# A change to a kernel

A Trainium2 kernel in raw Bass. Each change is traced through the code before it is run; then its result is given, and at the end why.

## The inputs

From the reference program:

~~~python
D_MODEL = 1024
BATCH = 1
SEQ = 256
DEPTH = 1
HEAD_DIM = 64
N_DIFF_HEADS = D_MODEL // HEAD_DIM // 2
DIFF_QK_DIM = HEAD_DIM // 2
N_DIL_HEADS = D_MODEL // HEAD_DIM // 2
N_HEADS_TOTAL = N_DIFF_HEADS + N_DIL_HEADS
MIX_WIDTH = N_HEADS_TOTAL * HEAD_DIM
DIL_PATTERNS = ((128, 1), (512, 4), (2048, 16))
Q_BLOCK = 128
N_EXPERTS = 32
TOP_K = 4
D_FF = D_MODEL
SWIGLU_LIMIT = 7.0
SWIGLU_ALPHA = 1.702
MOE_BLOCK = 256
NORM_EPS = 1e-5
DIFF_Q_COLS = N_DIFF_HEADS * 2 * DIFF_QK_DIM
DIFF_K_COLS = N_DIFF_HEADS * 2 * DIFF_QK_DIM
DIFF_V_COLS = N_DIFF_HEADS * HEAD_DIM
DIL_Q_COLS = N_DIL_HEADS * HEAD_DIM
DIL_K_COLS = N_DIL_HEADS * HEAD_DIM
DIL_V_COLS = N_DIL_HEADS * HEAD_DIM
IN_COLS = DIFF_Q_COLS + DIFF_K_COLS + DIFF_V_COLS + DIL_Q_COLS + DIL_K_COLS + DIL_V_COLS
kernel_name = "hybrid_diffattn_dilated_moe_block"
_drawn_inputs = setup_inputs
def setup_inputs(seed: int = 0) -> dict:
    key = jax.random.key(seed)
    ks = jax.random.split(key, 18)
    f32 = jnp.float32
    nrm = lambda k, shape, scale: jax.random.normal(k, shape, f32) * scale
    return {
        "x": nrm(ks[0], (BATCH, SEQ, D_MODEL), 1.0),
        "attn_norm_w": 1.0 + nrm(ks[1], (DEPTH, D_MODEL), 0.02),
        "w_in": nrm(ks[2], (DEPTH, D_MODEL, IN_COLS), D_MODEL ** -0.5),
        "diff_lambda_q1": nrm(ks[3], (DEPTH, DIFF_QK_DIM), 0.1),
        "diff_lambda_k1": nrm(ks[4], (DEPTH, DIFF_QK_DIM), 0.1),
        "diff_lambda_q2": nrm(ks[5], (DEPTH, DIFF_QK_DIM), 0.1),
        "diff_lambda_k2": nrm(ks[6], (DEPTH, DIFF_QK_DIM), 0.1),
        "diff_subln_w": 1.0 + nrm(ks[7], (DEPTH, HEAD_DIM), 0.02),
        "w_out": nrm(ks[8], (DEPTH, MIX_WIDTH, D_MODEL), MIX_WIDTH ** -0.5),
        "ffn_norm_w": 1.0 + nrm(ks[9], (DEPTH, D_MODEL), 0.02),
        "router_w": nrm(ks[10], (DEPTH, D_MODEL, N_EXPERTS), D_MODEL ** -0.5),
        "router_b": nrm(ks[11], (DEPTH, N_EXPERTS), 0.01),
        "w_gate_up": nrm(ks[12], (DEPTH, N_EXPERTS, D_MODEL, 2 * D_FF), D_MODEL ** -0.5),
        "b_gate_up": nrm(ks[13], (DEPTH, N_EXPERTS, 2 * D_FF), 0.01),
        "w_down": nrm(ks[14], (DEPTH, N_EXPERTS, D_FF, D_MODEL), D_FF ** -0.5),
        "b_down": nrm(ks[15], (DEPTH, N_EXPERTS, D_MODEL), 0.01),
        "final_norm_w": 1.0 + nrm(ks[16], (D_MODEL,), 0.02),
    }
def setup_inputs(seed=0):
    import zlib
    import numpy as np
    out = dict(_drawn_inputs(seed))
    spreads = {}
    factors = {'b_gate_up': 8.0, 'b_down': 8.0, 'final_norm_w': 2.858}
    for name, (base, spread) in spreads.items():
        noise = np.random.default_rng([zlib.crc32(name.encode()), seed]).standard_normal(out[name].shape)
        drawn = base * np.exp(spread * noise) if base else spread * noise
        out[name] = __import__('jax').numpy.asarray(drawn.astype(out[name].dtype))
    for name, factor in factors.items():
        out[name] = (out[name] * factor).astype(out[name].dtype)
    return out
~~~

## The kernel

This version passes the check below. Parts that the changes do not touch are left out, as marked.

~~~python
import numpy as np
import concourse.bass as bass
from concourse import mybir
from concourse.alu_op_type import AluOpType as ALU
from contextlib import ExitStack
F32 = mybir.dt.float32
I32 = mybir.dt.int32
U32 = mybir.dt.uint32
BF16 = mybir.dt.bfloat16
ACT = mybir.ActivationFunctionType
AX = mybir.AxisListType
P = 128
T, D = 256, 1024
TT = T // P
KT = D // P
HD = 64
NH = 8
DK = HD // 2
EPS = 1e-5
LAM_INIT = 0.8 - 0.6
NE, TOPK, FF = 32, 4, 1024
LIMIT, ALPHA = 7.0, 1.702
CAP = 64
PAIRS = NE // 2
ROUNDS = T // CAP
SLOPES = [2.0 ** (-8.0 * (i + 1) / (2 * NH)) for i in range(2 * NH)]
FAR = 1e30
# ... lines 28 to 33 stand in the diff
              w_gate_up, b_gate_up, w_down, b_down, final_norm_w, out):
    ctx = ExitStack()
    with ctx:
        def sb(name, shape, dt=F32):
            return ctx.enter_context(nc.sbuf_tensor(name, shape, dt))
        def sem(name):
            return ctx.enter_context(nc.semaphore(name))
        gu_ring = sb("gu_ring", [P, 2 * GUN, WS])
        dn_ring = sb("dn_ring", [P, 2 * DNN, WS])
        xres = sb("xres", [P, TT, D])
        mixed = sb("mixed", [P, 2 * WS + 2048 + 7424])
        hmix = mixed[:, 2 * WS:2 * WS + 2048].rearrange("p (a d) -> p a d", a=TT)
        shared = mixed[:, 2 * WS + 2048:2 * WS + 2048 + 7424]
        dn_odd = mixed[:, 0:4 * WS].rearrange("p (s c) -> p s c", s=4)
        dn_whole = [dn_ring[:, :, :], dn_odd]
        dn_slot = [dn_ring[:, 0:2, :], dn_ring[:, 2:4, :], dn_odd[:, 0:2, :], dn_odd[:, 2:4, :]]
        posm = sb("posm", [P, TT, 2 + NE * ROUNDS + 2])
        gates = sb("gates", [P, TT, NE + 1])
        ident = sb("ident", [P, P])
        iota = sb("iota", [P, CAP])
# ... lines 54 to 60 stand in the diff
        qkT = gu_ring[:, 13:15, :].rearrange("p s (m t) -> p (s m) t", t=T)
        vS = gu_ring[:, 15, :].rearrange("p (a c) -> p a c", a=TT)
        NB = 2 * FF + D
        dn_flat = dn_ring[:, :, :].rearrange("p s c -> p (s c)")
        bias_rows, bias_rest = dn_flat[:, 0:NB], dn_flat[:, 2 * WS:2 * WS + NB]
        def part(a, n):
            return shared[:, a:a + n]
        mixT = part(0, 2048).rearrange("p (k t) -> p k t", k=KT)
        x1T = [part(3584, 1024).rearrange("p (k t) -> p k t", k=KT)] * TT
        scores = [part(2048 + 768 * i, 768).rearrange("p (m j) -> p m j", m=2) for i in range(2)]
        probs = [part(3584 + 384 * i, 384) for i in range(2)]
        probsT = [part(4352, 384), part(2048 + 768 + 384, 384)]
        dist_diff = part(4736, 384)
        dist_dil = part(5120, 384)
        mult = part(5504, 384)
# ... lines 76 to 83 left out
        prm_rows = part(3584, P)[0:16, :]
        dist_int = part(4352, 384).bitcast(I32)
        mod_int = part(3584 + P, 384).bitcast(I32)
        sel_k = part(2048, 128).bitcast(BF16).rearrange("p (a k e) -> p a k e", a=TT, k=TOPK)
        selg_k = part(2304, 256).rearrange("p (a k e) -> p a k e", a=TT, k=TOPK)
        chosen = part(2560, TT * NE).rearrange("p (a e) -> p a e", a=TT)
        logits = part(2624, TT * NE).rearrange("p (a e) -> p a e", a=TT)
        slot0 = part(2688, TT * NE).rearrange("p (a e) -> p a e", a=TT)
        logitsT = part(3072, T)
        iota_1 = part(2848, CAP)
        iota_e = part(2752, NE)
        top_v = part(2784, 16).rearrange("p (a k) -> p a k", a=TT)
        top_i = part(2800, 16).bitcast(U32).rearrange("p (a k) -> p a k", a=TT)
        top_f = part(2816, 16).rearrange("p (a k) -> p a k", a=TT)
        top_e = part(2832, 16).rearrange("p (a k) -> p a k", a=TT)
# ... lines 99 to 104 stand in the diff
        selg = part(5504, 256).rearrange("p (a e n) -> p a e n", a=TT, e=2)
        bias_sel = [part(5760 + CAP // 2 * i, CAP // 2).bitcast(BF16) for i in range(2)]
        expert_of = part(5824, NE + 1)
        psum = ctx.enter_context(nc.psum_tensor("psum", [P, 8, 512], F32))
        bank = [psum[:, i, :] for i in range(8)]
        x_in = [sem(f"x_in{i}") for i in range(TT)]
        prm_in = sem("prm_in")
        small_in = sem("small_in")
        bias_in = sem("bias_in")
        rw_in = sem("rw_in")
        ffn_in = sem("ffn_in")
        w_in_first = [sem(f"w_in_first{i}") for i in range(2)]
# ... lines 117 to 123 stand in the diff
        dn_in = [sem(f"dn_in{i}") for i in range(4)]
        fw_in = sem("fw_in")
        gu_tail = [sem(f"gu_tail{i}") for i in range(6)]
        dn_tail = [sem(f"dn_tail{i}") for i in range(5)]
        gate_done = sem("gate_done")
        actT_rest = sem("actT_rest")
        actT_rest_done = sem("actT_rest_done")
        out_done = sem("out_done")
        pool_step = sem("pool_step")
        tables = sem("tables")
        tri_made = sem("tri_made")
        filler_made = sem("filler_made")
        dve_step = sem("dve_step")
        sq_done = sem("sq_done")
        weighted = sem("weighted")
# ... lines 139 to 199 left out
        gu_used = sem("gu_used")
        dn_used = sem("dn_used")
# ... lines 202 to 224 left out
        def _(sp):
            xv = x.rearrange(tok, p=P)
            for a in range(TT):
                sp.dma_start(xres[:, a, :], xv[:, a, :]).then_inc(x_in[a], 16)
            w_in_v = w_in.rearrange("o (k p) c -> p (o k) c", p=P)
            for k in range(2):
                sp.dma_start(gu_ring[:, 0, D * k:D * (k + 1)], w_in_v[:, k, 0:D]).then_inc(w_in_first[k], 16)
            for g in range(3):
                if g == 1:
                    for q in range(3):
                        rows = bias_rows[NE * q:NE * (q + 1), :]
                        sp.dma_start(rows[:, 0:2 * FF], b_gate_up[0, :, :]).then_inc(bias_in, 16)
                        sp.dma_start(rows[:, 2 * FF:NB], b_down[0, :, :]).then_inc(bias_in, 16)
                    for i, v in enumerate((lq1, lk1, lq2, lk2)):
                        sp.dma_start(lam_rows[:, i, :], v.broadcast_to([P, DK])).then_inc(small_in, 16)
                    sp.dma_start(rb[:, :], router_b.broadcast_to([P, NE])).then_inc(small_in, 16)
                for q in range(g == 0, 4):
                    s = 4 * g + q
                    sp.dma_start(gu_ring[:, s, :].rearrange("p (k c) -> p k c", k=2),
# ... lines 244 to 260 stand in the diff
                             dn_v[:, bass.ds(e, 1), q, :]).then_inc(dn_in[slot], 16)
            for s in range(GUN):
                if s == 2:
                    load_dn(1, 1, 0)
                    sp.wait_ge(bias_split, 1)
                    for q in range(4):
                        sp.dma_start(dn_ring[:, q, :].rearrange("p (k c) -> p k c", k=2),
                                     w_out_v[:, 2 * q:2 * q + 2, :]).then_inc(w_out_in[q], 16)
                if s < 6:
                    sp.wait_ge((dqk_used, eq_used, ev_used)[s // 2], 2 * (s % 2) + 2)
                elif s == 6:
                    sp.wait_ge(ev_used, 4)
                    sp.wait_ge(scores_done, NH)
                if s < 7:
                    load_gu(s // 4, s // 4, s % 4)
            sp.wait_ge(mixT_done, NH // 2)
            sp.dma_start(dn_odd[:, 2, :], dn_v[:, 1, 1, 0:WS]).then_inc(dn_in[3], 16)
            sp.wait_ge(scores_done, 2 * NH)
            sp.dma_start(gu_ring[:, 14, :], gu_v[:, 1, 3, 0:WS]).then_inc(gu_in[7], 16)
# ... lines 280 to 283 left out
            sp.dma_start(gu_ring[:, 15, :], gu_v[:, 1, 3, WS:2 * WS]).then_inc(gu_in[7], 16)
            sp.wait_ge(w_out_used, 9)
            sp.dma_start(dn_ring[:, 2, :], dn_v[:, 0, 1, 0:WS]).then_inc(dn_in[1], 16)
            sp.wait_ge(x1_done, 2 * TT)
            sp.dma_start(dn_ring[:, 3, :], dn_v[:, 0, 1, WS:2 * WS]).then_inc(dn_in[1], 16)
            sp.dma_start(dn_odd[:, 3, :], dn_v[:, 1, 1, WS:2 * WS]).then_inc(dn_in[3], 16)
            def gu(e, chunks=range(4)):
                for q in chunks:
                    sp.wait_ge(gu_used, GUN * (e // 2 - 1) + (4 * (e % 2) + q + 1) + EXTRA)
                    load_gu(e, e % 2, q)
            def dn(e):
                for q in range(DNN):
                    sp.wait_ge(dn_used, 2 * (e - 2) + q + 1)
                    load_dn(e, e % 2, q)
            def gu_part(e, k, value):
                sp.wait_ge(gu_used, value)
                sp.dma_start(gu_ring[:, k, :], gu_v[:, e, k // 2, WS * (k % 2):WS * (k % 2 + 1)]).then_inc(gu_in[k // 2], 16)
            sp.wait_ge(half_row_used, 1)
            sp.dma_start(gu_ring[:, 0, 0:FF], gu_v[:, 2, 0, 0:FF]).then_inc(gu_in[0], 16)
            sp.wait_ge(gu_used, 1)
            sp.dma_start(gu_ring[:, 0, FF:WS], gu_v[:, 2, 0, FF:WS]).then_inc(gu_in[0], 16)
            for k in range(1, 6):
                gu_part(2, k, k + 1)
            sp.wait_ge(gu_used, 7)
            load_gu(2, 0, 3)
            sp.wait_ge(rounds_ready, 1)
            more = sp.value_load(more_rounds[0:1, 0:1], min_val=0, max_val=ROUNDS - 1)
            gu(3)
            dn(2)
            dn(3)
            gu(4)
            dn(4)
            gu(5)
            dn(5)
# ... lines 318 to 324 stand in the diff
                    load_dn(e + half, half, q)
            def load_dn_wide(j, e, half):
# ... lines 327 to 338 stand in the diff
                    load_gu(e + half, half, q)
            j = more * PAIRS + (PAIRS - 2)
            for half in range(2):
                load_gu_late(j, NE - 4, half)
                load_dn_both(j, NE - 4, half)
            j = more * PAIRS + (PAIRS - 1)
# ... lines 345 to 351 stand in the diff
            sp.wait_ge(gu_used, j * GUN + EXTRA)
            for b in range(2):
                for q in range(2):
                    sp.dma_start(gu_ring[:, 14 + q, FF * b:FF * (b + 1)], last4[:, 2 + q, FF * b:FF * (b + 1)])\
                        .then_inc(gu_tail[2 + 2 * b + q], 16)
            sp.wait_ge(dn_used, j * (2 * DNN))
            sp.dma_start(dn_odd[:, 0, :], dn_v[:, NE - 1, 0, 0:WS]).then_inc(dn_tail[0], 16)
            sp.dma_start(dn_odd[:, 2, :], dn_v[:, NE - 1, 1, 0:WS]).then_inc(dn_tail[2], 16)
            sp.dma_start(dn_odd[:, 1, :], dn_v[:, NE - 1, 0, WS:2 * WS]).then_inc(dn_tail[1], 16)
            sp.dma_start(dn_odd[:, 3, 0:D], dn_v[:, NE - 1, 1, WS:WS + D]).then_inc(dn_tail[3], 16)
            sp.dma_start(dn_odd[:, 3, D:WS], dn_v[:, NE - 1, 1, WS + D:2 * WS]).then_inc(dn_tail[4], 16)
            sp.wait_ge(gu_used, j * GUN + EXTRA + 1)
            sp.dma_start(gu_ring[:, 0, 0:D], final_norm_w.rearrange("(a d) -> a d", a=1).broadcast_to([P, D]))\
                .then_inc(fw_in, 16)
# ... lines 366 to 419 left out
        def _(act):
            act.dma_start(prm_rows[0:8, :], attn_norm_w.rearrange("o (k p) -> (o k) p", p=P)).then_inc(prm_in, 16)
            act.dma_start(prm_rows[8:16, :], ffn_norm_w.rearrange("o (k p) -> (o k) p", p=P)).then_inc(prm_in, 16)
            def squares(a):
                return nc.scalar.activation(hmix[:, a, :], xres[:, a, :], ACT.Square, accum_out=st[:, a:a + 1])
            def x1_squares(a):
                b = (6, 2)[a]
                return nc.scalar.activation(psum[:, b:b + 2, :], xres[:, a, :].rearrange("p (c n) -> p c n", c=2), ACT.Square,
# ... lines 428 to 431 left out
            for b, turned in ((0, KT + 2), (2, KT + 6)):
# ... lines 433 to 438 left out
                for k in (2 * b, 2 * b + 1):
                    nc.scalar.activation(hT[:, k, :], bank[4 + b][:, T * (k % 2):T * (k % 2 + 1)], ACT.Copy,
                                         scale=prm[:, k:k + 1]).then_inc(hT_ready_a, 1)
            act.wait_ge(lam_sum, 1)
            nc.scalar.activation(st[:, 6:8], st[:, 4:6], ACT.Exp).then_inc(lam_exp, 1)
            for i in range(2):
                act.dma_start(prm[HD * i:HD * (i + 1), 16:17], subln_w.rearrange("o d -> d o")).then_inc(sub_in, 16)
            def keep_v(done, n, b0, c0):
                act.wait_ge(done, n)
                act.wait_ge(rs_ready, 1)
                for a in range(TT):
                    last = nc.scalar.activation(vS[:, a, c0:c0 + 512], bank[b0 + a][:, :], ACT.Copy,
# ... lines 451 to 463 left out
            def turn_probs(g):
# ... lines 465 to 467 left out
                elif g >= 1:
                    act.wait_ge(pv_done, min(g, NH))
                nc.scalar.activation(probsT[g % 2 if g >= NH else 0], bank[6][:, 0:384], ACT.Copy).then_inc(probsT_ready, 1)
            def keep_pv(g):
                act.wait_ge(pv_done, g + 1)
                nc.scalar.activation(hmix[:, :, HD * g:HD * (g + 1)],
                                     bank[7][:, 0:P].rearrange("p (a d) -> p a d", a=TT), ACT.Copy).then_inc(pv_read, 1)
            def keep_mixT(kt):
# ... lines 476 to 478 left out
                scale = prm[:, 16:17] if kt < NH // 2 else 1.0
                nc.scalar.activation(mixT[:, kt, :], bank[7][:, P:P + T], ACT.Copy, scale=scale)\
                    .then_inc(mixT_ready, 1)
            exps(0)
            for g in range(2 * NH + 1):
# ... lines 484 to 497 left out
                if g == NH:
                    act.wait_ge(scores_read, NH)
                    act.dma_start(rw, router_w.rearrange("o (k p) e -> p (o k) e", p=P)).then_inc(rw_in, 16)
                    act.dma_start(ffn_p[:, :].rearrange("p (q j) -> p q j", j=2),
                                  ffn_norm_w.rearrange("o (q p j) -> p (o q) j", p=P, j=2)).then_inc(ffn_in, 16)
            keep_mixT(NH - 1)
            for a in range(TT):
                if a == 1:
                    act.wait_ge(x1T_done, KT + 4)
                    nc.scalar.activation(x1T[1][:, 0:4, :].rearrange("p k t -> p (k t)"), bank[6][:, :], ACT.Copy)\
# ... lines 508 to 510 left out
                if a == 0:
                    act.wait_ge(x1T_done, 4)
                    nc.scalar.activation(x1T[0][:, 0:4, :].rearrange("p k t -> p (k t)"), bank[4][:, :], ACT.Copy)\
# ... lines 514 to 518 left out
            more = act.value_load(more_rounds[0:1, 0:1], min_val=0, max_val=ROUNDS - 1)
            act.wait_ge(consts, 2)
            nc.scalar.activation(st[:, 61:62], st[:, 61:62], ACT.Sigmoid, scale=ALPHA).then_inc(sig_top, 1)
            def keep_actT(n, width=512):
                act.wait_ge(actT_done, n)
                nc.scalar.activation(actT[:, 0:width], bank[7][:, 0:width], ACT.Copy).then_inc(actT_ready, 1)
            def keep_y(n):
                act.wait_ge(dn_used, n)
                nc.scalar.activation(yrow, bank[4][:, :], ACT.Copy).then_inc(yrow_ready, 1)
            def keep_comb(n, b=7):
                act.wait_ge(selT_done, n)
                nc.scalar.activation(combT, bank[b][:, 0:T], ACT.Copy).then_inc(combT_ready, 1)
            def expert(j, half, last=False):
                def nth(m, c):
                    return j * (2 * m) + (m * half + c)
                if last:
                    act.wait_ge(gate_done, 1)
                else:
                    act.wait_ge(gu_used, nth(4, 4) + EXTRA)
                nc.scalar.activation(sig_t, bank[2][:, :], ACT.Sigmoid, scale=ALPHA).then_inc(sig_ready, 1)
                keep_actT(nth(1, 1), 256 if last else 512)
                if last:
                    keep_comb(nth(1, 1), 2)
                    keep_y(nth(DNN, DNN))
                else:
                    keep_y(nth(DNN, DNN))
                    keep_comb(nth(1, 1))
# ... lines 546 to 553 stand in the diff
            keep_y(DNN)
            keep_comb(1)
            keep_actT(2)
# ... lines 557 to 567 stand in the diff
            expert(more * PAIRS + (PAIRS - 1), 0)
            expert(more * PAIRS + (PAIRS - 1), 1, last=True)
            for a in range(TT):
                act.wait_ge(acc_done, a + 1)
                b = (0, 5)[a]
                nc.scalar.activation(dn_odd[:, 3, D * a:D * (a + 1)].rearrange("p (c n) -> p c n", c=2), psum[:, b:b + 2, :],
                                     ACT.Square, accum_out=st[:, a:a + 1]).then_inc(sq_done, 1)
            out_v = out.rearrange(tok, p=P)
            for a in range(TT):
                c = 1 - a
                act.wait_ge(weighted, a + 1)
                act.wait_ge(rs_ready, 4 + NH // 2 + a)
                piece = hmix[:, a, 512 * c:512 * (c + 1)]
                nc.scalar.activation(piece, piece, ACT.Copy, scale=st[:, 2 + a:3 + a]).then_inc(piece_done_a, 1)
                act.wait_ge(piece_done_a, a + 1)
                act.dma_start(out_v[:, a, 512 * c:512 * (c + 1)], piece).then_inc(out_done, 16)
        @block.tensor
        def _(pe):
# ... lines 586 to 592 left out
            def turn_x(a, k):
                c = T * (k % 2) + P * a
                turn(bank[4 + k // 2][:, c:c + P], xres[:, a, P * k:P * (k + 1)]).then_inc(hT_done, 1)
            def project(chunk, k):
                s = 4 * chunk + k // 2
                base = D * (k % 2)
                w = gu_ring[:, s, base:base + D]
                if s == 0:
                    pe.wait_ge(w_in_first[k], 16)
                elif k % 2 == 0:
# ... lines 603 to 616 left out
            def project_half(chunk, h, k):
                g = (1, 2, 2)[chunk]
                w = gu_ring[:, 4 * g + k // 2, D * (k % 2):D * (k % 2) + D]
# ... lines 620 to 623 left out
                if chunk == EV:
                    last = mm(bank[h][:, :], hT[:, k, P * h:P * (h + 1)], w[:, 512:D], start=(k == 0), stop=(k == KT - 1))
# ... lines 626 to 633 left out
                elif k == KT - 1:
# ... lines 635 to 643 left out
            for k in range(KT):
# ... lines 645 to 655 left out
                elif k % 2 == 0:
# ... lines 657 to 720 left out
            def out_half(kt, a, c):
# ... lines 722 to 727 left out
                w0 = D * (kt % 2) + 512 * c
# ... lines 729 to 742 left out
            for g in range(2 * NH):
# ... lines 744 to 752 left out
                elif g % 2 and g + 1 < 2 * NH:
# ... lines 754 to 764 left out
                elif g >= NH + 2 and g % 2 == 0:
                    pv_pair(g - 2)
            def turn_x1(a, k):
# ... lines 768 to 772 left out
                turn(bank[b][:, c:c + P], xres[:, a, P * k:P * (k + 1)]).then_inc(x1T_done, 1)
            def router_logits(a):
                b, p0 = LOGITS[a]
                for k in range(KT):
# ... lines 777 to 779 left out
                    elif k == 4:
                        pe.wait_ge(x1T_ready_v, a + 1)
                    elif k == 6 and a == 1:
# ... lines 783 to 791 left out
            def begin_sum(a, c):
                return mm(bank[(0, 5)[a] + c][:, :], ident[:, :], xres[:, a, 512 * c:512 * (c + 1)], start=True,
# ... lines 794 to 814 left out
            def first_gather(k, a):
                b, c = k // 2 % 2, 2 * P * (k // 4) + P * (k % 2)
                rows = xres[:, a, :].rearrange("t (q p j) -> t q j p", p=P, j=2)[:, k // 2, k % 2, :]
# ... lines 818 to 839 left out
            def gather(v, turned=True):
                pe.wait_ge(sel_ready, v)
                for k in range(KT):
                    b, c = 2 + k // 4, P * (k % 4)
                    for a in range(TT):
                        rows = xres[:, a, P * k:P * (k + 1)]
                        if not turned:
                            rows = xres[:, a, :].rearrange("t (q p j) -> t q j p", p=P, j=2)[:, k // 2, k % 2, :]
# ... lines 848 to 870 left out
            def gate_up_bias(v, half, gathered=None, b0=2):
                pe.wait_ge(bias_sel_ready, v)
                for b in range(2):
                    if gathered is not None:
                        pe.wait_ge(xg_ready, gathered * 2 + (b + 1))
                    for c in range(2):
                        mm(bank[b0 + b][CAP * c:CAP * (c + 1), :], bias_sel[half][0:3 * NE, :],
                           group(bias3[0:3 * NE, FF * b:FF * (b + 1)], c), start=True, stop=False, skip_group_check=True)
            def times_gate_up(k, b, half, b0):
                w = gu_ring[:, 8 * half + k, FF * b:FF * (b + 1)]
                for c in range(2):
                    last = mm(bank[b0 + b][CAP * c:CAP * (c + 1), :], xg[:, k, CAP * half:CAP * (half + 1)],
# ... lines 883 to 885 left out
            def first_gate_up(ks):
                for k in ks:
# ... lines 888 to 894 left out
                    if k != 6:
                        last.then_inc(gu_used, 1)
# ... lines 897 to 902 left out
            def last_gate_up(v):
                for k in range(6):
                    if k >= 4:
                        pe.wait_ge(gu_tail[k - 4], 16)
                    elif k % 2 == 0:
                        pe.wait_ge(gu_in[4 + k // 2], 16 * (FIRST + 2))
                    for b in range(2):
                        last = times_gate_up(k, b, 1, 2)
                    if k % 2:
                        last.then_inc(gu_used, 1)
                pe.wait_ge(yrow_ready, v)
                down_bias(1)
                for b in range(2):
                    for k in (6, 7):
# ... lines 917 to 931 stand in the diff
                        last = times_gate_up(k, b, half, b0)
                    if k % 2:
                        last.then_inc(gu_used, 1)
            def down_wide(j, half):
                pe.wait_ge(dn_wide[half], j * 16 - 16 * (FIRST - 1))
                for k in range(KT):
                    a0 = P * (k % 4) + CAP * (k // 4)
                    for c in range(2):
                        w0 = D * (k % 2) + 512 * c
                        last = mm(bank[4][CAP * c:CAP * (c + 1), :], actT[:, a0:a0 + CAP],
                                  dn_whole[half][:, k // 2, w0:w0 + 512], start=False, stop=(k == KT - 1),
                                  skip_group_check=True)
                    if k % 4 == 3:
                        last.then_inc(dn_used, 1)
            def nth_down(n, half):
                return [(2 * half + q, 16 * (n + (q == 1))) for q in range(DNN)]
            def down(j, half, loaded, tail=False):
                for k in (0, 1, 4, 5, 2, 3, 6, 7) if tail else range(KT):
# ... lines 950 to 956 left out
                    elif k % 4 == 0:
                        pe.wait_ge(dn_in[slot], value)
                    a0 = P * (k % 4) + CAP * (k // 4)
                    for c in range(2):
                        w0 = D * (k % 2) + 512 * c
# ... lines 962 to 964 left out
                    if k == KT - 1 or k == 3:
                        last.then_inc(dn_used, 1)
# ... lines 967 to 974 left out
            def expert(j, half, loaded, last_one=False, turned=True):
                def nth(m, c):
                    return j * (2 * m) + (m * half + c)
                list(combine(nth(1, 0)))
                if not last_one:
                    down_bias(half)
                turn_act(nth(1, 1), 3 if last_one else 7)
                if half == 0:
                    gate_up_bias(nth(1, 2), 1)
                elif last_one:
                    turn_sel(nth(1, 1), 2)
                else:
                    gather(j + 2, turned)
                pe.wait_ge(actT_ready, nth(1, 1))
                if last_one:
                    down(j, half, loaded, tail=True)
                    return
                if loaded is None:
                    down_wide(j, half)
                else:
                    down(j, half, loaded)
                turn_sel(nth(1, 1))
                if half == 1:
                    gate_up_bias(nth(1, 2), 0, j + 2)
# ... lines 999 to 1009 left out
                    last.then_inc(gather_done, 1)
            first_gate_up(range(4, KT))
            pe.wait_ge(rounds_ready, 1)
            gate_up_bias(2, 1, b0=5)
            gate_up(0, 1, ks=range(4), b0=5, wide=False)
            turn_act(1)
            gate_up(0, 1, ks=range(4, KT), b0=5, wide=False)
            down_bias(0)
            pe.wait_ge(actT_ready, 1)
            down(0, 0, nth_down(1, 0))
            turn_sel(1)
            pe.wait_ge(act_ready, 2)
            for a in range(TT):
                for c in range(2):
# ... lines 1024 to 1045 stand in the diff
            expert(j, 0, nth_down(FIRST + 1, 0))
            gate_up(j, 1, late=1)
            expert(j, 1, nth_down(FIRST + 1, 1))
            gate_up(j + 1, 0, late=2)
            j = more * PAIRS + (PAIRS - 1)
            expert(j, 0, nth_down(FIRST + 2, 0))
            last_gate_up(more * (2 * PAIRS) + 2 * PAIRS - 1)
            expert(j, 1, nth_down(FIRST + 2, 1), last_one=True)
            for last in combine(more * (2 * PAIRS) + 2 * PAIRS):
                last.then_inc(acc_done, 1)
        @block.vector
        def _(dve):
            V = nc.vector
            count = [0]
            def link(ins):
# ... lines 1061 to 1067 left out
            def mean_square(rs_count, sums, value):
                dve.wait_ge(sums, value)
                V.tensor_scalar(st[:, 0:2], st[:, 0:2], 1.0 / D, EPS, ALU.mult, ALU.add).then_inc(ms_ready, 1)
                dve.wait_ge(rs_ready, rs_count)
            dve.wait_ge(prmT_done, 1)
            V.tensor_copy(prm[:, 0:16], bank[0][:, 0:16]).then_inc(prm_ready, 1)
            dve.wait_ge(prm_ready, 1)
            for b, turned in ((1, KT + 4), (3, KT + 8)):
                dve.wait_ge(hT_done, turned)
                V.tensor_tensor(hT[:, 2 * b:2 * b + 2, :], bank[4 + b][:, :].rearrange("p (k t) -> p k t", k=2),
                                prm[:, 2 * b:2 * b + 2].unsqueeze(2).broadcast_to([P, 2, T]), ALU.mult)\
# ... lines 1079 to 1177 left out
            for g in range(2 * NH):
# ... lines 1179 to 1190 left out
                if g == 2:
                    dve.wait_ge(sub_in, 16 * 2)
                    V.tensor_scalar(prm[:, 16:17], prm[:, 16:17], 1.0 - LAM_INIT, None, ALU.mult).then_inc(sub_ready, 1)
# ... lines 1194 to 1203 left out
            V.tensor_tensor(rw, rw, prm[:, 8:16].unsqueeze(2).broadcast_to([P, KT, NE]), ALU.mult).then_inc(rw_ready, 1)
# ... lines 1205 to 1209 left out
            def choose_bias(e, half):
                V.tensor_copy(bias_sel[half][0:3 * NE, :],
                              expert_of[0:3 * NE, bass.ds(e, 1)].broadcast_to([3 * NE, CAP])).then_inc(bias_sel_ready, 1)
            choose_bias(0, 0)
            def add_x1(a):
                for c in range(2):
                    dve.wait_ge(x1_done, 2 * a + c + 1)
                    xs = xres[:, a, 512 * c:512 * (c + 1)]
# ... lines 1218 to 1222 left out
            def mean_of(a):
                dve.wait_ge(sq_done, 2 + a)
                V.tensor_scalar(st[:, a:a + 1], st[:, a:a + 1], 1.0 / D, EPS, ALU.mult, ALU.add).then_inc(ms_ready, 1)
# ... lines 1226 to 1229 left out
            wide = [P, TOPK, NE]
            def choose_experts(a):
# ... lines 1232 to 1241 left out
                V.tensor_tensor(sel_k[:, a, :, :], iota_e.unsqueeze(1).broadcast_to(wide),
                                top_f[:, a, 0:TOPK].unsqueeze(2).broadcast_to(wide), ALU.is_equal)\
# ... lines 1244 to 1278 left out
            dve.wait_ge(ffn_in, 16)
            dve.wait_ge(top_exp, 2)
            link(V.reciprocal(st[:, 52:54], st[:, 48:50]))
            link(V.tensor_tensor(top_e[:, :, 0:TOPK], top_e[:, :, 0:TOPK],
                                 st[:, 52:54].unsqueeze(2).broadcast_to([P, TT, TOPK]), ALU.mult))
            link(V.tensor_tensor(selg_k, sel_k, top_e[:, :, 0:TOPK].unsqueeze(3).broadcast_to(wide2), ALU.mult))
            first_xg(0)
            first_xg(1)
            link(V.tensor_reduce(gates[:, :, 0:NE], selg_k.rearrange("p a k e -> p a e k"), AX.X, ALU.add))
            link(V.tensor_copy(gates[:, :, NE:NE + 1], gates[:, :, 0:1]))
            four = [P, TT, 2, CAP]
            def one_hot(dst, c, n):
                return V.tensor_tensor(dst, posm[:, :, bass.ds(c, n)].unsqueeze(3).broadcast_to(four),
                                       iota[:, :].unsqueeze(1).unsqueeze(1).broadcast_to(four), ALU.is_equal)
            def choose(pos_c, gate_c, chain):
# ... lines 1294 to 1300 stand in the diff
                                    w[:, 4 * b:4 * b + 4].unsqueeze(2).broadcast_to([P, 4, P]), ALU.mult)\
                        .then_inc(xg_ready, 1)
            for r in range(ROUNDS):
                link(V.tensor_scalar(posm[:, :, 2 + NE * r:2 + NE * (r + 1)], slot0, 1.0 + CAP * r, None, ALU.subtract))
            for i in range(2, 4):
                first_xg(i)
            dve.wait_ge(counts_done, 1)
            link(V.reduce_max(st[:, 54:55], bank[5][:, 0:NE], AX.X))
            link(V.tensor_scalar(st[:, 55:56], st[:, 54:55], float(CAP), 1.0, ALU.is_gt, ALU.add))
            for r in range(2, ROUNDS):
                link(V.scalar_tensor_tensor(out=st[:, 55:56], in0=st[:, 54:55], scalar=float(CAP * r), in1=st[:, 55:56],
                                            op0=ALU.is_gt, op1=ALU.add))
            V.tensor_scalar(more_rounds[:, :], st[:, 55:56], 1.0, None, ALU.subtract).then_inc(rounds_ready, 1)
            choose(2, 0, link)
# ... lines 1315 to 1317 left out
            more = dve.value_load(more_rounds[0:1, 0:1], min_val=0, max_val=ROUNDS - 1)
# ... lines 1319 to 1325 left out
            def activate(n, chain, b0=2, sig=sig_t):
                chain(V.tensor_scalar(up_t, bank[b0 + 1][:, :], 1.0 - LIMIT, 1.0 + LIMIT, ALU.max, ALU.min))
                dve.wait_ge(sig_ready, n)
                chain(V.scalar_tensor_tensor(out=up_t, in0=bank[b0][:, :], scalar=LIMIT, in1=up_t, op0=ALU.min,
# ... lines 1330 to 1332 left out
            def expert(j, half, chain, last=False, last_pair=False):
                def nth(m, c):
                    return j * (2 * m) + (m * half + c)
                i = j % PAIRS
                if not last:
                    dve.wait_ge(bias_used, nth(1, 0))
                    choose_bias(i * 2 + (half + 1), 1 - half)
                if half == 0 and not last_pair:
                    next_sel(j, chain)
                if last:
                    dve.wait_ge(sig_ready, nth(1, 1))
                    chain(V.scalar_tensor_tensor(out=sig_t, in0=bank[2][:, :], scalar=LIMIT, in1=sig_t, op0=ALU.min,
                                                 op1=ALU.mult))
                    dve.wait_ge(gu_used, nth(4, 4) + EXTRA)
                    chain(V.tensor_scalar(up_t, bank[3][:, :], 1.0 - LIMIT, 1.0 + LIMIT, ALU.max, ALU.min))
                    V.scalar_tensor_tensor(out=act_t, in0=sig_t, scalar=st[:, 59:60], in1=up_t, op0=ALU.min,
                                           op1=ALU.mult).then_inc(act_ready, 1)
                    dve.wait_ge(actT_rest_done, 1)
                    V.tensor_copy(actT[:, 256:512], bank[3][:, 256:512]).then_inc(actT_rest, 1)
                    return
                dve.wait_ge(gu_used, nth(4, 4) + EXTRA)
                activate(nth(1, 1), chain)
                if half == 1:
                    keep_xg(j + 2)
                dve.wait_ge(selT_done, nth(1, 1))
                choose(j * 2 + (half + 3), i * 2 + (half + 1), chain)
            def pair(j, last_pair=False):
# ... lines 1360 to 1362 left out
                    ins.then_inc(dve_loop, 1)
                    dve.wait_ge(dve_loop, (j - 1) * STEPS + at[0])
                expert(j, 0, chain, last_pair=last_pair)
                expert(j, 1, chain, last=last_pair, last_pair=last_pair)
            choose_bias(1, 1)
            next_sel(0, link)
            dve.wait_ge(gu_used, 4 + EXTRA)
            activate(1, link)
            dve.wait_ge(gu_used, 8 + EXTRA)
            activate(2, link, 5, yrow)
            dve.wait_ge(selT_done, 1)
            choose(3, 1, link)
            dve.wait_ge(bias_used, 1)
            choose_bias(2, 0)
# ... lines 1377 to 1386 stand in the diff
            pair(more * PAIRS + (PAIRS - 1), True)
            final_w = gu_ring[:, 0, 0:D]
            dve.wait_ge(fw_in, 16)
            for a in range(TT):
                c = 1 - a
                dve.wait_ge(sq_done, 4 + a)
                V.tensor_scalar(st[:, a:a + 1], st[:, a:a + 1], 1.0 / D, EPS, ALU.mult, ALU.add).then_inc(ms_ready, 1)
                V.tensor_tensor(hmix[:, a, 512 * c:512 * (c + 1)], bank[(0, 5)[a] + c][:, :],
                                final_w[:, 512 * c:512 * (c + 1)], ALU.mult).then_inc(weighted, 1)
                dve.wait_ge(rs_ready, 4 + NH // 2 + a)
                V.scalar_tensor_tensor(out=hmix[:, a, 512 * a:512 * (a + 1)], in0=bank[(0, 5)[a] + a][:, :],
                                       scalar=st[:, 2 + a:3 + a], in1=final_w[:, 512 * a:512 * (a + 1)],
                                       op0=ALU.mult, op1=ALU.mult).then_inc(piece_done, 1)
_INS = ['x', 'attn_norm_w', 'w_in', 'diff_lambda_q1', 'diff_lambda_k1', 'diff_lambda_q2', 'diff_lambda_k2',
        'diff_subln_w', 'w_out', 'ffn_norm_w', 'router_w', 'router_b', 'w_gate_up', 'b_gate_up', 'w_down', 'b_down',
        'final_norm_w']
def kernel(**inputs):
# ... lines 1404 to 1411 left out
    out = nc.dram_tensor("out_0_dram", (1, T, D), F32, kind="ExternalOutput").ap()
# ... lines 1413 to 1415 left out
~~~

## The check

Each version is built for the chip and then run in the instruction-level simulator with its race detector on. The run must end, and the outputs must be finite and agree with the reference within bounds. A version can fail by a data race, a semaphore race, a deadlock, NaN or inf, wrong values, a read of memory that it has not written, or a refusal by the build. The simulator fills memory that was never written with NaN and refuses most reads of bytes that still belong to an earlier tile. The race detector takes semaphore waits and drains, with what follows from them, as order. Queue order serves between TensorE's matmuls and transposes, except in the row-tile case below; on another engine it does not order a compute instruction's write after an earlier compute instruction's read, whatever the distance. It also counts as data races, when nothing orders them, two engines on one PSUM bank and 32-partition quadrant, reads included; two matmuls from different row tiles of one tiling mode into one bank and quadrant; and two Pool instructions in which different Q7 cores both read or both write the same 16 partitions, the cores being counted from each operand's start partition. A wait on an engine's compute instruction covers its earlier compute instructions. Most reads of SBUF or PSUM bytes last written under another tensor's name are refused, padding included.

## Change 1, to the kernel above

~~~diff
--- before.py
+++ after.py
@@ -28,6 +28,7 @@
 WS = 2048
 GUN, DNN = 8, 2
 FIRST = 3
+PARTS = 11
 SCRATCH = 256
 EXTRA = 3
 def moe_block(nc, x, attn_norm_w, w_in, lq1, lk1, lq2, lk2, subln_w, w_out, ffn_norm_w, router_w, router_b,
@@ -54,7 +55,7 @@
         prm = sb("prm", [P, 17])
         rb = sb("rb", [P, NE])
         ffn_p = sb("ffn_p", [P, KT])
-        ffn_4 = prm[:, 0:KT]
+        ffn_8 = prm[:, 0:KT]
         st = sb("st", [P, 64])
         more_rounds = sb("more_rounds", [P, 1], I32)
         hT = gu_ring[:, 12, :].rearrange("p (k t) -> p k t", k=KT)
@@ -99,6 +100,7 @@
         xg = part(3584, 1024).rearrange("p (k n) -> p k n", k=KT)
         up_t = act_t = part(2560, 512)
         sig_t = actT = part(2048, 512)
+        x1_stage = part(2048, D)
         combT = part(3328, 256)
         yrow = part(4608, 512)
         sel = part(5248, 256).rearrange("p (a e n) -> p a e n", a=TT, e=2)
@@ -117,7 +119,8 @@
         w_in_in = [sem(f"w_in_in{i}") for i in range(12)]
         w_out_in = [sem(f"w_out_in{i}") for i in range(4)]
         gu_in = [sem(f"gu_in{i}") for i in range(GUN)]
-        gu_wide = [sem(f"gu_wide{i}") for i in range(4)]
+        gu_whole = [sem(f"gu_whole{i}") for i in range(2)]
+        gu_part_in = [sem(f"gu_part_in{i}") for i in range(4)]
         dn_wide = [sem(f"dn_wide{i}") for i in range(2)]
         x1_copied = sem("x1_copied")
         x1_turned = sem("x1_turned")
@@ -244,17 +247,20 @@
                                  w_in_v[:, 2 * q:2 * q + 2, D * g:D * (g + 1)]).then_inc(w_in_in[s], 16)
             w_out_v = w_out.rearrange("o (k p) c -> p (o k) c", p=P)
             gu_v = w_gate_up[0, :, :, :].rearrange("e (q p j) c -> p e q (j c)", p=P, j=2)
-            gu_v4 = w_gate_up[0, :, :, :].rearrange("e (q p j) c -> p e q (j c)", p=P, j=4)
+            gu_v8 = w_gate_up[0, :, :, :].rearrange("e (p j) c -> p e (j c)", p=P)
             dn_v = w_down[0, :, :, :].rearrange("e (p q k) c -> p e q (k c)", p=P, k=4)
             dn_v8 = w_down[0, :, :, :].rearrange("e (p k) c -> p e (k c)", p=P)
             def load_gu(e, half, q):
                 s = 4 * half + q
-                w = gu_v[:, e, q, :] if e < 4 else gu_v4[:, e, q // 2, 2 * WS * (q % 2):2 * WS * (q % 2 + 1)]
+                w = gu_v[:, e, q, :] if e < 4 else gu_v8[:, e, 2 * WS * q:2 * WS * (q + 1)]
                 sp.dma_start(gu_ring[:, 2 * s:2 * s + 2, :].rearrange("p j c -> p (j c)"), w).then_inc(gu_in[s], 16)
-            def load_wide(e, half, q):
+            def load_whole(e, half):
+                sp.dma_start(gu_ring[:, GUN * half:GUN * (half + 1), :].rearrange("p (e j) c -> p e (j c)", e=1),
+                             gu_v8[:, bass.ds(e, 1), :]).then_inc(gu_whole[half], 16)
+            def load_part(e, half, q):
                 r = GUN * half + 4 * q
-                sp.dma_start(gu_ring[:, r:r + 4, :].rearrange("p (e j) c -> p e (j c)", e=1),
-                             gu_v4[:, bass.ds(e, 1), q, :]).then_inc(gu_wide[2 * half + q], 16)
+                sp.dma_start(gu_ring[:, r:r + 4, :].rearrange("p j c -> p (j c)"),
+                             gu_v8[:, e, 4 * WS * q:4 * WS * (q + 1)]).then_inc(gu_part_in[2 * half + q], 16)
             def load_dn(e, half, q):
                 slot = 2 * half + q
                 sp.dma_start(dn_slot[slot].rearrange("p (e j) c -> p e (j c)", e=1),
@@ -318,7 +324,10 @@
             def load_gu_half(j, e, half):
                 for q in range(2):
                     sp.wait_ge(gu_used, j * GUN + (4 * half + 2 * q + 2 - GUN + EXTRA))
-                    load_wide(e + half, half, q)
+                    load_part(e + half, half, q)
+            def load_gu_whole(j, e, half):
+                sp.wait_ge(gu_used, j * GUN + (4 * half + 4 - GUN + EXTRA))
+                load_whole(e + half, half)
             def load_dn_both(j, e, half):
                 for q in range(DNN):
                     sp.wait_ge(dn_used, j * (2 * DNN) + (DNN * half + q + 1 - 2 * DNN))
@@ -327,12 +336,19 @@
                 sp.wait_ge(dn_used, j * (2 * DNN) + (DNN * half - DNN))
                 sp.dma_start(dn_whole[half].rearrange("p (e s) c -> p e (s c)", e=1),
                              dn_v8[:, bass.ds(e + half, 1), :]).then_inc(dn_wide[half], 16)
-            with sp.Fori(0, more * PAIRS + (PAIRS - FIRST - 2)) as i:
-                j = i + FIRST
+            for half in range(2):
+                load_gu_half(FIRST, 2 * FIRST, half)
+                load_dn_wide(FIRST, 2 * FIRST, half)
+            with sp.Fori(0, more * PAIRS + (PARTS - FIRST - 1)) as i:
+                j = i + (FIRST + 1)
                 e = (j % PAIRS) * 2
                 for half in range(2):
-                    load_gu_half(j, e, half)
+                    load_gu_whole(j, e, half)
                     load_dn_wide(j, e, half)
+            for n in range(PARTS, PAIRS - 2):
+                for half in range(2):
+                    load_gu_half(more * PAIRS + n, 2 * n, half)
+                    load_dn_wide(more * PAIRS + n, 2 * n, half)
             def load_gu_late(j, e, half, chunks=range(4)):
                 for q in chunks:
                     sp.wait_ge(gu_used, j * GUN + (4 * half + q + 1 - GUN + EXTRA))
@@ -345,7 +361,7 @@
             load_gu_late(j, NE - 2, 0)
             load_dn_both(j, NE - 2, 0)
             load_gu_late(j, NE - 2, 1, range(2))
-            last4 = gu_v4[:, NE - 1, 1, :].rearrange("p (j c) -> p j c", j=4)
+            last4 = gu_v8[:, NE - 1, 4 * WS:8 * WS].rearrange("p (j c) -> p j c", j=4)
             sp.wait_ge(gu_used, j * GUN - 1 + EXTRA)
             sp.dma_start(gu_ring[:, 12, :], last4[:, 0, :]).then_inc(gu_tail[0], 16)
             sp.dma_start(gu_ring[:, 13, :], last4[:, 1, :]).then_inc(gu_tail[1], 16)
@@ -546,8 +562,8 @@
             act.wait_ge(gu_used, 4 + EXTRA)
             nc.scalar.activation(sig_t, bank[2][:, :], ACT.Sigmoid, scale=ALPHA).then_inc(sig_ready, 1)
             keep_actT(1)
-            act.dma_start(ffn_4.rearrange("p (q j) -> p q j", j=4),
-                          ffn_norm_w.rearrange("o (q p j) -> p (o q) j", p=P, j=4)).then_inc(ffn_in, 16)
+            act.dma_start(ffn_8.rearrange("p (o j) -> p o j", o=1),
+                          ffn_norm_w.rearrange("o (p j) -> p o j", p=P)).then_inc(ffn_in, 16)
             act.wait_ge(gu_used, 8 + EXTRA)
             nc.scalar.activation(yrow, bank[5][:, :], ACT.Sigmoid, scale=ALPHA).then_inc(sig_ready, 1)
             act.wait_ge(act_ready, 2)
@@ -557,11 +573,12 @@
             keep_y(2 * DNN)
             keep_comb(2)
             act.wait_ge(combT_ready, 2)
-            for i in range(2 * TT):
-                if i:
-                    act.wait_ge(x1_turned, i)
-                nc.scalar.activation(bank[7][:, :], xres[:, i // 2, 512 * (i % 2):512 * (i % 2 + 1)], ACT.Copy)\
-                    .then_inc(x1_copied, 1)
+            act.wait_ge(dn_used, 2 * DNN)
+            for a in range(TT):
+                if a:
+                    act.wait_ge(x1_turned, a)
+                nc.scalar.activation(x1_stage, xres[:, a, :], ACT.Copy).then_inc(x1_copied, 1)
+            act.wait_ge(x1_turned, TT)
             with act.Fori(0, more * PAIRS + (PAIRS - 2)) as i:
                 expert(i + 1, 0)
                 expert(i + 1, 1)
@@ -917,15 +934,18 @@
                         pe.wait_ge(gu_tail[2 + 2 * b + k - 6], 16)
                         last = times_gate_up(k, b, 1, 2)
                     last.then_inc((gate_done, gu_used)[b], 1)
-            def gate_up(j, half, ks=range(KT), b0=2, wide=True, late=0):
+            def gate_up(j, half, ks=range(KT), b0=2, wide=True, late=0, part=0):
                 for k in ks:
                     s = 4 * half + k // 2
                     if late and k % 2 == 0:
                         pe.wait_ge(gu_in[s], 16 * (FIRST + late) + parts_more(s))
                     elif late:
                         pass
-                    elif wide and k % 4 == 0:
-                        pe.wait_ge(gu_wide[2 * half + k // 4], j * 16 - 16 * (FIRST - 1))
+                    elif part:
+                        if k % 4 == 0:
+                            pe.wait_ge(gu_part_in[2 * half + k // 4], 16 * part)
+                    elif wide and k == 0:
+                        pe.wait_ge(gu_whole[half], j * 16 - 16 * FIRST)
                     elif not wide and k % 2 == 0:
                         pe.wait_ge(gu_in[s], j * 16 + 16 + parts_more(s))
                     for b in range(2):
@@ -1024,22 +1044,32 @@
                     begin_sum(a, c)
             expert(0, 1, nth_down(1, 1), turned=False)
             gate_up(1, 0, wide=False)
-            pe.wait_ge(x1_turned, 2 * TT)
+            pe.wait_ge(x1_turned, TT)
             for j in range(1, FIRST):
                 expert(j, 0, nth_down(j + 1, 0))
                 gate_up(j, 1, wide=False)
                 expert(j, 1, nth_down(j + 1, 1))
-                gate_up(j + 1, 0, wide=(j + 1 == FIRST))
+                gate_up(j + 1, 0, wide=False, part=int(j + 1 == FIRST))
+            expert(FIRST, 0, None)
+            gate_up(FIRST, 1, part=1)
+            expert(FIRST, 1, None)
+            gate_up(FIRST + 1, 0)
             more = pe.value_load(more_rounds[0:1, 0:1], min_val=0, max_val=ROUNDS - 1)
-            with pe.Fori(0, more * PAIRS + (PAIRS - FIRST - 3)) as i:
-                j = i + FIRST
+            with pe.Fori(0, more * PAIRS + (PARTS - FIRST - 2)) as i:
+                j = i + (FIRST + 1)
                 expert(j, 0, None)
                 gate_up(j, 1)
                 expert(j, 1, None)
                 gate_up(j + 1, 0)
+            for n in range(PARTS - 1, PAIRS - 3):
+                j = more * PAIRS + n
+                expert(j, 0, None)
+                gate_up(j, 1, part=max(0, n - PARTS + 2))
+                expert(j, 1, None)
+                gate_up(j + 1, 0, part=n - PARTS + 3)
             j = more * PAIRS + (PAIRS - 3)
             expert(j, 0, None)
-            gate_up(j, 1)
+            gate_up(j, 1, part=PAIRS - 3 - PARTS + 2)
             expert(j, 1, None)
             gate_up(j + 1, 0, late=1)
             j = more * PAIRS + (PAIRS - 2)
@@ -1294,7 +1324,7 @@
                 chain(one_hot(selg, pos_c, 1))
                 V.tensor_tensor(selg, selg, gates[:, :, bass.ds(gate_c, 1)].unsqueeze(3).broadcast_to(four),
                                 ALU.mult).then_inc(selg_ready, 1)
-            def keep_xg(v, w=ffn_4):
+            def keep_xg(v, w=ffn_8):
                 for b in range(2):
                     dve.wait_ge(gather_done, v * 2 + (b + 1))
                     V.tensor_tensor(xg[:, 4 * b:4 * b + 4, :], bank[2 + b][:, :].rearrange("p (k n) -> p k n", k=4),
@@ -1377,10 +1407,11 @@
             keep_xg(2, ffn_p)
             dve.wait_ge(selT_done, 2)
             choose(4, 2, link)
-            for i in range(2 * TT):
-                dve.wait_ge(x1_copied, i + 1)
-                V.tensor_copy(xres[:, i // 2, 512 * (i % 2):512 * (i % 2 + 1)].rearrange("t (j p) -> t j p", j=4),
-                              bank[7][:, :].rearrange("t (p j) -> t j p", j=4)).then_inc(x1_turned, 1)
+            for a in range(TT):
+                dve.wait_ge(x1_copied, a + 1)
+                V.tensor_copy(xres[:, a, :].rearrange("t (j p) -> t j p", j=KT),
+                              x1_stage.rearrange("t (p j) -> t j p", j=KT)).then_inc(x1_turned, 1)
+            dve.wait_ge(x1_turned, TT)
             dve.wait_ge(ffn_in, 16 * 2)
             with dve.Fori(0, more * PAIRS + (PAIRS - 2)) as i:
                 pair(i + 1)
~~~

### Trace

1. Hunks in order.
- `PARTS = 11` is added.
- `ffn_4` becomes `ffn_8 = prm[:, 0:KT]`.
- `x1_stage = part(2048, D)` is new.
- `gu_wide` (4) is replaced by `gu_whole` (2) and `gu_part_in` (4).
- `gu_v4` becomes `gu_v8`. `load_wide` splits into `load_whole` (8 rows, one DMA) and `load_part` (4 rows).
- SP gets `load_gu_whole`. Pair 3 is peeled, the loop covers whole loads, and a peeled tail does pairs `PARTS`..13.
- `last4` is cut from `gu_v8`.
- The ACT ffn DMA takes the `(p j)` layout.
- ACT copies x1 to `x1_stage` instead of bank 7, with `x1_turned` counted to `TT`.
- PE `gate_up` gets `part`, and the loops are peeled.
- `keep_xg` defaults to `ffn_8`.
- DVE reorders from `x1_stage` with j=KT.

2. Feature order. DVE writes `xres[:, a, 128j+p]` from stage element `8p+j`. A turned gather of block k then puts feature 8p+k on partition p. `gu_v8` `"e (p j) c -> p e (j c)"` puts feature 8p+j in row j of partition p, and `ffn_8` uses the same `(p j)`. Do pairs 0 and 1 keep the old order? `load_gu` uses `gu_v` for e < 4, while pair 1 is gathered with `turned=False` and `ffn_p`. Pair 2 (experts 4, 5) uses `gu_v8` and is gathered after `pe.wait_ge(x1_turned, TT)`. In a further round, pairs 0 and 1 come through `load_whole`, also `gu_v8`. All orders agree.

3. `last4`: `4 * WS:8 * WS` is rows j=4..7. Ring rows 12..15 are k=4..7 of half 1, which matches the old half-row meaning under the new order.

4. Stage bytes. `x1_stage` is 2048..3071, exactly `sig_t/actT` (2048..2559) and `act_t/up_t` (2560..3071). `combT` starts at 3328, so it is clear. Can PE still read `actT` when ACT writes? ACT waits `dn_used` 4, the last matmul of the second down. Is `act_t` still being transposed? `keep_actT(2)` has waited for `actT_done` 2. The second stage copy waits `x1_turned` 1, so DVE has finished reading the first. Afterwards ACT waits `x1_turned` 2 before `sig_t` is rewritten in `expert(1, 0)`, and DVE waits the same value before `pair(1)` writes `up_t`.

5. Is DVE's overwrite of `xres` ordered against PE? `begin_sum` and `gather(2)` read the old order. DVE runs `keep_xg(2, ffn_p)` first, which waits `gather_done` 6, and a wait on PE covers its earlier instructions. ACT's own read of `xres` is covered by `x1_copied` a+1. The operands are all SBUF and fp32, legal on ScalarE and VectorE.

6. SP ring reuse. `load_gu_whole(j, e, half)` waits `gu_used >= 8j + 4*half + 4 - 8 + 3`. For j=4, half=0 that is 31. Pair 3 half 0 ends at 8*3+4+3 = 31, so rows 0..7 are free. For half 1 it is 35, which pair 3 half 1 reaches. A whole row is 8*2048*4 = 65,536 bytes per partition and is a contiguous run, so descriptor counts stay tiny beside 65,535 per engine.

7. SP trips for more=0. Pair 3 is loaded by parts, so each `gu_part_in` reaches 16. The Fori count is 16-worth of `more` plus 11-3-1 = 7, so i=0..6 and j=4..10. The old count of 11 gave j=3..13, so the end is exclusive. `gu_whole[half]` rises to 16 for pair 4 and to 112 for pair 10. The tail n=11, 12, 13 takes `gu_part_in` to 32, 48, 64.

8. PE, first trips. `gate_up(3, 0, part=1)` waits `gu_part_in[0]`, `[1]` at 16. `gate_up(3, 1, part=1)` waits `[2]`, `[3]` at 16. `gate_up(4, 0)` waits `gu_whole[0] >= 64 - 48 = 16`. Each matches its load. `down_wide(3, ·)` waits 48-32 = 16 on `dn_wide`, matching pair 3's load.

9. PE loop. The count is 11-3-2 = 6, so j=4..9. For j=6, `gate_up(6, 1)` waits `gu_whole[1] >= 48`, the third whole load (pairs 4, 5, 6). The last trip, j=9, ends with `gate_up(10, 0)`, which waits `gu_whole[0] >= 112`. That is correct.

10. PE peeled tail: `for n in range(PARTS - 1, PAIRS - 3)` gives n=10, 11, 12. At n=10 half 1 is `gate_up(j, 1, part=max(0, n - PARTS + 2))`. The value is max(0, 10-11+2) = 1, not 0. Is that the right load? Pair 10 half 1 was brought in by `load_whole` on `gu_whole[1]`. With part=1 the branch taken is `elif part:`, waiting `gu_part_in[2]` and `[3] >= 16`, already met by pair 3. The branch with `gu_whole[half]` is skipped.

11. Does another wait cover rows 8..15 of pair 10? SP issues whole half 0, dn half 0, whole half 1, dn half 1. Before `gate_up(10, 1)` PE has waited `gu_whole[0]` at 112 and, in `expert(10, 0, None)`, `dn_wide[0]` at 10*16-32 = 128. Both belong to DMAs issued before the half-1 weights. `dn_wide[1]` for pair 10 comes later and is another DMA. The Trainium skill's page "DMA: Bandwidth & Descriptors" says only the full completion count shows that all data landed, and queues do not order DMAs. So the matmuls read `gu_ring[:, 8..15, :]` with nothing ordering them after the DMA write.

12. Follow-on: `load_part` for pair 11 half 1 waits only `gu_used` from those matmuls, so it too is unordered after the whole DMA.

13. Remaining counts. n=10 half 0 of pair 11 uses part=2 (32). n=11 half 1 uses 2, pair 12 uses 3, n=12 half 1 uses 3. Pair 13 half 0 uses 4, and its half 1 uses 16-3-11+2 = 4 (64). All match. The late pairs keep `gu_in` values. A larger `more` shifts both loops by 16 and keeps the same hole at pair `more*16+10`. No wait is unreachable, so no hang appears.

14. The finding is one missing wait, present on every run: PE reads pair 10's second-half gate/up weights without waiting on `gu_whole[1]`. Stale weights could also give wrong values, but the unordered access is met first. The forecast is a data race on `gu_ring` rows 8..15.

Verdict before the run: it fails with a data race (chance of passing: 3 in 100).

### Result

The version failed with a data race.

~~~text
RaceCondition: Single-core race (core 0)
READ(gu_ring) without proper synchronization with prior op WRITE(gu_ring) that updates gu_whole1 to 112, but this READ only waited on gu_whole1 >= 96. The prior op is SDMA packets on HWDGE queue of SP (qSPDynamicHW) engines 0,1,2,3,4,5,6,7,8,9,10,11,12,13,14,15 (#105 on engine 0).
Prior Instruction I-231 :  SP DMACopy out=[dt.float32@gu_ring_set+16384:[[32768, 128], [1, 16384]], R64[SP_bcreg0_lo:SP_bcreg0_hi]] in=[dt.float32@in_w_gate_up_dram_set:R[SP_tmp_229][[16384, 128], [1, 16384]], R64[SP_bcreg0_lo:SP_bcreg0_hi]] queue=qSPDynamicHW mode=Copy oob_is_err=True cce_op=AluOpType.bypass single_packet=False ant_dge_precooked=True  update:S[gu_whole1]+=16
Current Instruction I-2460 :  PE Matmult wait:S[gu_part_in2]>=16 out=[dt.float32@psum_set+1024:[[4096, 64], [1, 512]]] in=[dt.float32@gu_ring_set+16384:[[32768, 128], [8, 128], [1, 4]], dt.float32@mixed_set+9792:[[13568, 128], [1, 64]]] start_tensor_calc=False stop_tensor_calc=False tile_size=(128, 64) tile_position=(0, 0) 
~~~

## Trying a fix

Steps 10 and 11 found this fault. SP's write is pair 10's second-half `load_whole`, which takes `gu_whole1` to 112. PE's read waits only on `gu_part_in2` >= 16, pair 3's value, and holds `gu_whole1` >= 96 from pair 9. The repair must give `part=0` at `n = PARTS - 1`, and keep 2 and 3 for pairs 11 and 12.

~~~diff
--- before.py
+++ after.py
@@ -1065,5 +1065,5 @@
                 j = more * PAIRS + n
                 expert(j, 0, None)
-                gate_up(j, 1, part=max(0, n - PARTS + 2))
+                gate_up(j, 1, part=(n - PARTS + 2 if n >= PARTS else 0))
                 expert(j, 1, None)
                 gate_up(j + 1, 0, part=n - PARTS + 3)
~~~

At n=10 the call now takes the `wide` branch and waits `gu_whole[1]` >= 160 - 48 = 112, which the seventh whole load reaches; each further round adds 256 on both sides. Pairs 11 and 12 keep 32 and 48, so no wait becomes unreachable. The later part load of rows 8..15 follows through `gu_used`. The remaining risk is a fault in the late pairs that the race hid, but their printed counts agree. Chance of passing: 92 in 100.

The patched version passed the check.

The pass confirms the wait on `gu_whole[1]` for pair 10 and bears out the forecast. The patched version was not run on a chip. The patch cures the fault: the read now waits on the DMA that fills its rows. It adds no order beyond that and keeps the whole and part loads. The printed code shows no other place to mend, since at n=10 `part=n - PARTS + 3` correctly gives 2 for pair 11, whose part loads take their semaphores to 32.

## Why change 1 failed

The deciding rule is in the Trainium skill's page "DMA: Bandwidth & Descriptors": only the full completion count shows that all data has landed. Before the change, `gate_up` waited on `gu_wide[2 * half + k // 4]` with a threshold computed from `j`, so the last wide pair and its half had their own wait. A chip could likewise multiply stale weights (not run).

The trace in hindsight. The forecast before the run was right. Step 10 decided it by evaluating the clamped index and finding a wait that an earlier pair had already met. Step 11 ruled out `gu_whole[0]` and `dn_wide[0]` as cover, and the message agrees.

Step 12 named a second hazard: pair 11's half-1 part load could overwrite rows after matmuls that never waited for pair 10's load. The message does not report it. In the patched version those matmuls wait on `gu_whole[1]`, and `load_part` follows them through `gu_used`, so it is gone. The pass also supports steps 2 to 5 on the new feature order and stage buffer.

To carry over. When a loop's load is split into whole and part forms on different semaphores, tabulate for each pair and half which semaphore its load increments and which its reader waits on. Check the peeled boundary trip first, where a clamped index such as `max(0, ...)` may select the wrong branch.
